# A change to a kernel

A Trainium2 kernel in raw Bass. Each change is traced through the code before it is run; then its result is given, and at the end why.

## The inputs

From the reference program:

~~~python
D_MODEL = 1024
BATCH = 1
SEQ = 512
DEPTH = 2
DEC_BATCH = 8
DEC_SEQ = 4
PAST_LEN = 2048
PAGE_SIZE = 128
N_META = 16
N_ATTN = (DEPTH + 1) // 2
N_SSM = DEPTH // 2
WINDOW = 128
BLOCK = WINDOW
HEAD_DIM = 128
ATTN_WIDTH = 2 * D_MODEL
N_HEADS = ATTN_WIDTH // HEAD_DIM
N_KV_HEADS = 4
GQA_GROUP = N_HEADS // N_KV_HEADS
ATTN_PROJ = ATTN_WIDTH + 2 * N_KV_HEADS * HEAD_DIM + ATTN_WIDTH
D_INNER = 2 * D_MODEL
SSM_HEAD_DIM = 64
SSM_HEADS = D_INNER // SSM_HEAD_DIM
D_STATE = 128
SSM_GROUPS = 4
CONV_W = 4
CONV_DIM = D_INNER + 2 * SSM_GROUPS * D_STATE
SSM_PROJ = D_INNER + CONV_DIM + SSM_HEADS
SSM_CHUNK = 128
EPS = 1e-6
kernel_name = "swa_sink_mamba2_interleaved_step"
_drawn_inputs = setup_inputs
def setup_inputs(seed: int = 0) -> dict:
    key = jax.random.key(seed)
    ks = jax.random.split(key, 24)
    f32 = jnp.float32
    w_buf = min(WINDOW, PAST_LEN)
    nrm = lambda k, shape, s=1.0: jax.random.normal(k, shape, f32) * s
    dt0 = jnp.exp(jax.random.uniform(ks[15], (N_SSM, SSM_HEADS), f32) * (math.log(0.1) - math.log(0.001)) + math.log(0.001))
    return {
        "x_prompt": nrm(ks[0], (BATCH, SEQ, D_MODEL)),
        "x_sample": nrm(ks[1], (DEC_BATCH, DEC_SEQ, D_MODEL)),
        "cache_k": nrm(ks[2], (N_ATTN, DEC_BATCH, w_buf, N_KV_HEADS, HEAD_DIM)),
        "cache_v": nrm(ks[3], (N_ATTN, DEC_BATCH, w_buf, N_KV_HEADS, HEAD_DIM)),
        "state_conv": nrm(ks[4], (N_SSM, DEC_BATCH, CONV_W - 1, CONV_DIM)),
        "state_ssm": nrm(ks[5], (N_SSM, DEC_BATCH, SSM_HEADS, SSM_HEAD_DIM, D_STATE), 0.1),
        "meta_tokens": nrm(ks[6], (N_META, D_MODEL)),
        "norm_w": 1.0 + nrm(ks[7], (DEPTH, D_MODEL), 0.02),
        "w_attn_in": nrm(ks[8], (N_ATTN, D_MODEL, ATTN_PROJ), D_MODEL ** -0.5),
        "q_norm_w": 1.0 + nrm(ks[9], (N_ATTN, HEAD_DIM), 0.02),
        "k_norm_w": 1.0 + nrm(ks[10], (N_ATTN, HEAD_DIM), 0.02),
        "attn_sinks": nrm(ks[11], (N_ATTN, N_HEADS), 0.5),
        "w_attn_out": nrm(ks[12], (N_ATTN, ATTN_WIDTH, D_MODEL), ATTN_WIDTH ** -0.5),
        "w_ssm_in": nrm(ks[13], (N_SSM, D_MODEL, SSM_PROJ), D_MODEL ** -0.5),
        "conv_w": nrm(ks[14], (N_SSM, CONV_W, CONV_DIM), CONV_W ** -0.5),
        "conv_b": nrm(ks[16], (N_SSM, CONV_DIM), 0.01),
        "dt_bias": dt0 + jnp.log(-jnp.expm1(-dt0)),
        "a_log": jnp.log(jax.random.uniform(ks[17], (N_SSM, SSM_HEADS), f32, 1.0, 16.0)),
        "d_skip": 1.0 + nrm(ks[18], (N_SSM, SSM_HEADS), 0.02),
        "ssm_norm_w": 1.0 + nrm(ks[19], (N_SSM, D_INNER), 0.02),
        "w_ssm_out": nrm(ks[20], (N_SSM, D_INNER, D_MODEL), D_INNER ** -0.5),
    }
def setup_inputs(seed=0):
    import zlib
    import numpy as np
    out = dict(_drawn_inputs(seed))
    spreads = {}
    factors = {'q_norm_w': 8.0,
     'attn_sinks': 64.0,
     'conv_b': 3.328,
     'd_skip': 15.302,
     'ssm_norm_w': 12.419}
    for name, (base, spread) in spreads.items():
        noise = np.random.default_rng([zlib.crc32(name.encode()), seed]).standard_normal(out[name].shape)
        drawn = base * np.exp(spread * noise) if base else spread * noise
        out[name] = __import__('jax').numpy.asarray(drawn.astype(out[name].dtype))
    for name, factor in factors.items():
        out[name] = (out[name] * factor).astype(out[name].dtype)
    return out
~~~

## The kernel

This version passes the check below. Parts that the changes do not touch are left out, as marked.

~~~python
from contextlib import ExitStack
import numpy as np
import concourse.bass as bass
from concourse import mybir
F32 = mybir.dt.float32
F32R = mybir.dt.float32r
ACT = mybir.ActivationFunctionType
ALU = mybir.AluOpType
P = 128
D_MODEL, SEQ, N_META, DEC_B, DEC_S = 1024, 512, 16, 8, 4
PROMPT = N_META + SEQ
SAMPLE = DEC_B * DEC_S
T = PROMPT + SAMPLE
HALF = T // 2
GROUPS = 4
HEADS = 4
WIDTH = HEADS * P
# ... lines 18 to 24 left out
UNITS = len(ORDER)
STAGES = 2 * GROUPS
HALO = 3
SEG = HALO + DEC_S
CONV_IN = HALO + PROMPT + DEC_B * SEG
# ... lines 30 to 39 left out
C_ID, C_MASK, C_CAUS, C_SMASK, C_LAST, C_BTOK, C_BEND, C_RESET, C_SATT = np.cumsum(
# ... lines 41 to 66 left out
def plan():
    slabs, halves = [], []
    def add(kind, stage, count, tiles_per_slab, first=0):
# ... lines 70 to 90 left out
def build(nc, x_prompt, x_sample, cache_k, cache_v, state_conv, state_ssm, meta_tokens, norm_w,
# ... lines 92 to 95 left out
    slab_no = {key: n for n, key in enumerate(slabs)}
# ... lines 97 to 135 left out
    with ctx:
# ... lines 137 to 195 left out
        xc = at("xc", [P, HEADS, T])
# ... lines 197 to 210 left out
        sT = [at(f"sT{i}", [P, WIDTH]) for i in range(2)]
# ... lines 212 to 216 left out
        last = at("last", [P, 3, P], offset=where["sT0"])
# ... lines 218 to 227 left out
        conv_tok = at("conv_tok", [24, 768], offset=where["xw"])
# ... lines 229 to 238 left out
        pS = ctx.enter_context(nc.psum_tensor("pS", [P, 2, 512], F32))
        pT_ = ctx.enter_context(nc.psum_tensor("pT_", [P, 2, 512], F32))
        pO = ctx.enter_context(nc.psum_tensor("pO", [P, 2, 512], F32))
        flat = lambda t: t[:, :, :].rearrange("p a b -> p (a b)")
        fS, fT, fO = flat(pS), flat(pT_), flat(pO)
        misc = pO[:, 1, :]
        def sem(name):
            return ctx.enter_context(nc.semaphore(name))
# ... lines 247 to 256 left out
        sqx_ready, ssx_done, rs_ready = sem("sqx_ready"), sem("ssx_done"), sem("rs_ready")
# ... lines 258 to 261 left out
        s_done, soft_a, exp_done, p_ready = sem("s_done"), sem("soft_a"), sem("exp_done"), sem("p_ready")
        t_done, pt_ready, pv_done, o_ready = sem("t_done"), sem("pt_ready"), sem("pv_done"), sem("o_ready")
        silu_ready, og_ready, og_hi, og_lo = sem("silu_ready"), sem("og_ready"), sem("og_hi"), sem("og_lo")
        dve_step, act_step = sem("dve_step"), sem("act_step")
# ... lines 266 to 269 left out
        ci_in, hal_tr, conv_done, act_ready = sem("ci_in"), sem("hal_tr"), sem("conv_done"), sem("act_ready")
# ... lines 271 to 273 left out
        ec_ready, yoff_read = sem("ec_ready"), sem("yoff_read")
# ... lines 275 to 278 left out
        seg_done, l_done, m_done = sem("seg_done"), sem("l_done"), sem("m_done")
        a_done, xw_done, b_done = sem("a_done"), sem("xw_done"), sem("b_done")
        st_done, d_done = sem("st_done"), sem("d_done")
        sn_in = [sem(f"sn_in{i}") for i in range(STATE_SLOTS)]
# ... lines 283 to 288 stand in the diff
        yt_done, yout_ready = sem("yt_done"), sem("yout_ready")
        y_out = [sem(f"y_out{i}") for i in range(2)]
        ident = cst[:, C_ID:C_ID + P]
        conv_wc = lambda tap, tile: par[:, tap * 24 + tile:tap * 24 + tile + 1]
# ... lines 293 to 315 left out
        def part_of(part):
            return slice(EARLY, T) if part else slice(0, EARLY)
        block = ctx.enter_context(nc.Block())
        @block.sync
        def _(sp):
# ... lines 321 to 324 left out
            def load_slabs(upto):
                while issued[0] < upto:
                    n = issued[0]
                    if n >= RAW_SLOTS:
                        sp.wait_ge(w_hi, n - RAW_SLOTS + 1)
                        sp.wait_ge(w_lo, n - RAW_SLOTS + 1)
                    dst = slab_view(raw[n % RAW_SLOTS], slabs[n][0])
                    for c0, w, src in slab_source(n):
                        sp.dma_start(dst[:, :, c0:c0 + w], src).then_inc(w_raw[n % RAW_SLOTS], 16)
                    issued[0] += 1
            load_slabs(2)
# ... lines 336 to 356 left out
            for s in range(GROUPS):
                load_slabs(slab_no[("gate", s, 1)] + 1)
# ... lines 359 to 368 left out
                load_slabs(slab_no[("gate", s, 1)] + 2)
# ... lines 370 to 377 left out
            load_slabs(slab_no[("x", GROUPS, 0)] + 1)
# ... lines 379 to 382 left out
            for g in range(GROUPS):
# ... lines 384 to 386 left out
                else:
                    sp.wait_ge(rs_ready, 2)
                for c0, w, d0 in ((g * WIDTH, WIDTH, 0), (2048 + g * P, P, WIDTH), (2560 + g * P, P, WIDTH + P)):
                    sp.dma_start(conv_tok[:, d0:d0 + w], sc[:, c0:c0 + w]).then_inc(ci_in, 16)
# ... lines 391 to 393 left out
                    u = DEC_B * g + b
                    if u >= STATE_SLOTS:
                        sp.wait_ge(sn_out[u % STATE_SLOTS], 16 * (u // STATE_SLOTS))
                    sp.dma_start(s_in[u % STATE_SLOTS][:, :, :], rows(state_ssm, b)).then_inc(sn_in[u % STATE_SLOTS], 16)
# ... lines 398 to 403 stand in the diff
                    load_slabs(slab_no[("x", s, 1)] + 1)
                    sp.wait_ge(a_ready, 1)
                    sp.dma_start(a_scratch, aT[:, :]).then_inc(a_out, 16)
                load_slabs(slab_no[("z", s, 1)] + 1)
# ... lines 408 to 412 left out
                load_slabs(slab_no[("z", s, 1)] + 2)
# ... lines 414 to 419 left out
                load_slabs(min(slab_no[("z", s, 1)] + 4, len(slabs)))
            sp.wait_ge(fs_ready, GROUPS)
            sp.dma_start(final_dst(GROUPS - 1), sT[0][:, :].rearrange("p (t n) -> p t n", t=HEADS)).then_inc(fs_out, 16)
# ... lines 423 to 438 left out
        def _(pool):
# ... lines 440 to 443 left out
            def split_lo(upto):
                while done[0] < upto:
# ... lines 446 to 450 left out
                    for c in range(0, m, LO_PIECE):
                        piece = slice(c, c + LO_PIECE)
                        ins = pool.tensor_tensor(w_lo_buf[n % LO_SLOTS][:, piece], raw[n % RAW_SLOTS][:, piece],
# ... lines 454 to 456 left out
            def decay_state(g, u):
                if u >= 2:
                    pool.wait_ge(b_done, UNITS * g + u + 1)
                    pool.wait_ge(st_done, 5 * g + u - 1)
                    k = ORDER[u] - 1
# ... lines 462 to 467 stand in the diff
                if k > 1:
                    pool.wait_ge(sx_ready, k - 1)
                first = sqx[0] if k == 1 else xsum
                pool.tensor_tensor(xsum[:, :], first[:, :], sqx[k % 2][:, :], ALU.add).then_inc(sx_ready, 1)
                if k == 5:
                    split_lo(slab_no[("dt", GROUPS, 0)] + 1)
            for g in range(GROUPS):
                s = GROUPS + g
                split_lo(slab_no[("z", s, 1)] + 1)
                for u, c in enumerate(ORDER):
                    n = LEN[c]
                    if u == (2 if g + 1 < GROUPS else 5):
                        split_lo(slab_no[("z", s, 1)] + 2)
# ... lines 481 to 484 left out
                        a_j = tok2[0:n, 1, c, SSM_H * g:SSM_H * (g + 1)].unsqueeze(2).to_broadcast([n, SSM_H, n])
                        pool.tensor_tensor(e, e, a_j, ALU.subtract).then_inc(seg_done, 1)
                    decay_state(g, u - 1)
# ... lines 488 to 493 stand in the diff
            done = [0]
            steps = [0]
            def link(ins):
                steps[0] += 1
                ins.then_inc(act_step, 1)
                act.wait_ge(act_step, steps[0])
            def split_hi(count=1):
                for _ in range(count):
# ... lines 502 to 506 left out
                    act.activation(w_hi_buf[n % HI_SLOTS][:, 0:m], raw[n % RAW_SLOTS][:, 0:m],
                                   ACT.Copy).then_inc(w_hi, 1)
# ... lines 509 to 511 left out
            act.dma_start(ident, consts[:, C_ID:C_ID + P]).then_inc(s_ident, 16)
# ... lines 513 to 529 left out
            def norm_scale(layer):
                act.wait_ge(ssx_done, layer + 1)
                v = rs[:, :].rearrange("p (h t) -> p h t", h=2)
                sums = pO[:, :, 0:HALF] if layer else fO[:, X_AT:X_AT + T].rearrange("p (h t) -> p h t", h=2)
                link(act.activation(v, sums, ACT.Ln, bias=eps[:, 0:1], scale=1.0 / D_MODEL))
                act.activation(v, v, ACT.Exp, scale=-0.5).then_inc(rs_ready, 1)
            act.wait_ge(par_tr, 1)
            act.activation(par[:, 0:122], misc[:, 0:122], ACT.Copy).then_inc(par_ready, 1)
            act.activation(par[:, 122:154], misc[:, 128:160], ACT.Copy).then_inc(par_ready, 1)
# ... lines 539 to 548 left out
            for k in range(KM):
                act.wait_ge(x_tr, k + 1)
                src = fS if k % 2 == 0 else fT
                act.activation(x[:, k, :], src[:, X_AT:X_AT + T], ACT.Copy).then_inc(x_ready, 1)
# ... lines 553 to 564 left out
            def exps(s, u):
                c, v = ORDER[u], UNITS * s + u
                n, cc = LEN[c], colsum(c)
                act.wait_ge(soft_a, v + 1)
# ... lines 569 to 580 left out
            def copy_pT(s, u):
# ... lines 582 to 585 left out
                if c == 5:
                    act.activation(pT[:, 0:1024], fT[:, :], ACT.Copy)
                    act.activation(pT[0:32, 1024:1152], misc[0:32, 64:192], ACT.Copy).then_inc(pt_ready, 1)
                elif c == 0:
                    act.activation(pT[0:16, 0:64], fT[0:16, 0:64], ACT.Copy).then_inc(pt_ready, 1)
                elif c == 1:
                    act.activation(pT[0:16, 0:512], fT[0:16, 0:512], ACT.Copy)
                    act.activation(pT[:, 512:1024], fT[:, 512:1024], ACT.Copy).then_inc(pt_ready, 1)
                else:
                    act.activation(pT[:, 0:1024], fT[:, :], ACT.Copy).then_inc(pt_ready, 1)
            def copy_o(s, u):
# ... lines 597 to 601 left out
                act.activation(o[:, :, COL[c]:COL[c] + n],
                               pO[:, 0, 0:4 * n].rearrange("p (h n) -> p h n", h=HEADS),
                               ACT.Copy).then_inc(o_ready, 1)
            for s in range(GROUPS):
# ... lines 606 to 627 left out
                act.activation(tok[0:32, 7, :], fT[0:32, 896:1024], ACT.Copy).then_inc(tok_ready, 1)
# ... lines 629 to 653 left out
                for h in range(HEADS):
                    act.wait_ge(og_ready, 4 * s + h + 1)
                    act.activation(og_hi1[:, h, :], gate[:, h, :], ACT.Copy).then_inc(og_hi, 1)
# ... lines 657 to 659 left out
            act.activation(aneg[:, :], aexp[:, :], ACT.Copy, scale=-1.0).then_inc(neg_a, 1)
# ... lines 661 to 669 left out
            link(act.activation(t2[:, :], t1[:, :], ACT.Abs))
            act.activation(t2[:, :], t2[:, :], ACT.Exp, scale=-1.0).then_inc(dt_e, 1)
            act.wait_ge(dt_u, 1)
            link(act.activation(t4[:, :], t3[:, :], ACT.Ln))
            act.activation(aT[:, :], t4[:, :], ACT.Exp, scale=-1.0).then_inc(dt_ln, 1)
            split_hi()
            def silu_conv(g, i):
# ... lines 677 to 680 left out
                dst = bc[:, i, :] if i < 2 else xc[:, i - 2, :]
                b = conv_bc(conv_tile(g, i))
                act.activation(dst[:, 0:PROMPT], cv[k % 2][:, 0:PROMPT], ACT.Silu, bias=b)
                act.activation(dst[:, PROMPT:T].rearrange("p (b s) -> p b s", b=DEC_B),
                               cv[k % 2][:, PROMPT + HALO:CONV_IN].rearrange("p (b s) -> p b s", s=SEG)[:, :, 0:DEC_S],
                               ACT.Silu, bias=b).then_inc(act_ready, 1)
            def skip(g):
# ... lines 688 to 692 left out
                for t in range(HEADS):
                    act.activation(y[:, t, :], xc[:, t, :], ACT.Copy,
# ... lines 695 to 706 left out
            def load_ec(g, u):
# ... lines 708 to 710 left out
                elif g:
                    act.wait_ge(d_done, 5 * (g - 1) + u + 2)
                src = a_scratch[SSM_H * g:SSM_H * (g + 1), COL[c]:COL[c] + P].rearrange("(t e) n -> e t n", e=2)
# ... lines 714 to 719 stand in the diff
                    act.activation(y_hi[:, t, part_of(part)], z[:, t, part_of(part)], ACT.Copy).then_inc(og_hi, 1)
            for g in range(GROUPS):
                s = GROUPS + g
                silu_conv(g, 0)
                if g:
                    high_y(g - 1, 0)
# ... lines 726 to 731 stand in the diff
                if g:
                    split_hi()
                silu_conv(g, 3)
                split_hi(1 if g else 2)
                silu_conv(g, 4)
# ... lines 737 to 742 left out
                act.activation(conv_new[:, :], fT[0:27, 0:768], ACT.Copy).then_inc(cn_new, 1)
                exp_tables()
                if g == 0:
                    act.wait_ge(last_ready, 1)
                    act.activation(ealast[:, :, :].rearrange("p c h -> p (c h)"),
                                   last[:, 0:2, :].rearrange("p a b -> p (a b)")[:, 0:160], ACT.Exp)
                    act.activation(dec_s[:, :, :].rearrange("p t b -> p (t b)"), last[:, 2, :], ACT.Exp)
                    act.activation(ea_s[:, :, :].rearrange("p t b -> p (t b)"), pO[:, 0, :], ACT.Exp)
# ... lines 751 to 765 left out
                for b in range(DEC_B):
                    ins = act.activation(bmask[:, b, :], b_parts[:, :].bitcast(F32), ACT.Copy,
                                         scale=cst[0:STACK, C_BTOK + b:C_BTOK + b + 1])
                ins.then_inc(bmask_ready, 1)
                for b in range(DEC_B):
# ... lines 771 to 781 left out
                    act.activation(sT[b % 2][:, :], pO[:, b % 2, :], ACT.Copy).then_inc(sT_ready, 1)
# ... lines 783 to 795 left out
                def square_y(part):
                    for t in range(HEADS):
                        act.wait_ge(yz_ready, 8 * g + 4 * part + t + 1)
                        act.activation(xc[:, t, part_of(part)], z[:, t, part_of(part)], ACT.Square).then_inc(sqy_ready, 1)
                def scale_y(part):
                    act.wait_ge(ssy_done, 2 * g + part + 1)
                    v = rg[:, part_of(part)]
                    n = T - EARLY if part else EARLY
                    link(act.activation(v, pS[:, part, 0:n], ACT.Ln, bias=eps[:, 0:1], scale=1.0 / WIDTH))
                    act.activation(v, v, ACT.Exp, scale=-0.5).then_inc(rg_ready, 1)
# ... lines 806 to 809 left out
                if g + 1 < GROUPS:
                    split_hi()
                else:
                    high_y(g, 0)
# ... lines 814 to 821 stand in the diff
                if t >= 2:
                    act.wait_ge(y_out[t % 2], 32 * (t // 2))
                src = fS if t % 2 == 0 else fT
                act.activation(yout[t % 2][:, 0:4, :].rearrange("p c d -> p (c d)"), src[:, 0:512], ACT.Copy)
                act.activation(yout[t % 2][0:32, 4, :], src[0:32, 512:640], ACT.Copy).then_inc(yout_ready, 1)
        @block.tensor
        def _(pe):
            def project(kind, s, tile, half):
                j = half_no[(kind, s, tile, half)]
                per = per_slab[kind]
                n = slab_no[(kind, s, tile // per)]
                if tile % per == 0 and half == 0:
                    pe.wait_ge(w_hi, n + 1)
                    pe.wait_ge(w_lo, n + 1)
                if j >= 2:
                    pe.wait_ge(p_evac, j - 1)
                hi = slab_view(w_hi_buf[n % HI_SLOTS], kind)
                lo = slab_view(w_lo_buf[n % LO_SLOTS], kind)
                cols = slice((tile % per) * P, (tile % per + 1) * P)
                tk = slice(half * HALF, (half + 1) * HALF)
                if kind == "out":
                    depth = HEADS
                    a_hi, a_lo = (og_hi1, og_lo1) if s < GROUPS else (y_hi, y_lo)
                else:
                    depth = KM
                    a_hi, a_lo = h_hi, h_lo
                dst = pp[:, j % 2, 0:HALF]
                for k in range(depth):
                    if kind == "out":
                        if tile == 0 and (half == 0 or s >= GROUPS):
                            done = 4 * s if s < GROUPS else 4 * GROUPS + 8 * (s - GROUPS) + 4 * half
                            pe.wait_ge(og_hi, done + k + 1)
                            pe.wait_ge(og_lo, done + k + 1)
                    elif (kind, s) == ("dt", GROUPS) and half == 0:
                        pe.wait_ge(h_ready, KM + k + 1)
                    pe.matmul(dst, hi[:, k, cols], a_hi[:, k, tk], start=(k == 0), stop=False)
                    pe.matmul(dst, hi[:, k, cols], a_lo[:, k, tk], start=False, stop=False)
                    mm = pe.matmul(dst, lo[:, k, cols], a_hi[:, k, tk], start=False, stop=(k == depth - 1))
                mm.then_inc(p_done, 1)
            def tile_of(kind, s, tile):
                for half in range(2):
                    project(kind, s, tile, half)
            def sum_tokens():
                for c in SQUARE_ORDER:
                    n = LEN[c]
                    pe.wait_ge(tsq_ready, SQUARE_ORDER.index(c) + 1)
                    mm = pe.matmul(fO[:, X_AT + COL[c]:X_AT + COL[c] + n], ssum[0:n, c:c + 1].to_broadcast([n, P]),
                                   ident[0:n, 0:n], start=True, stop=True)
# ... lines 870 to 876 left out
            def first_tile():
                hi, lo = slab_view(w_hi_buf[0], "kv"), slab_view(w_lo_buf[0], "kv")
                tk = [slice(half * HALF, (half + 1) * HALF) for half in range(2)]
# ... lines 880 to 898 left out
            pe.transpose(misc[:, 128:160], partok[0:32, 1, :], ident[0:32, 0:32]).then_inc(par_tr, 1)
# ... lines 900 to 921 left out
            def scores(s, u):
# ... lines 923 to 928 left out
                if v:
                    pe.wait_ge(soft_a, v)
# ... lines 931 to 986 left out
            for s in range(GROUPS):
# ... lines 988 to 994 left out
                if s:
                    pe.wait_ge(soft_a, UNITS * s)
# ... lines 997 to 1017 left out
                pe.transpose(fT[0:32, 896:1024], kT[:, PROMPT:T], ident).then_inc(tok_tr, 1)
                if s == 0:
                    pe.wait_ge(rs_ready, 1)
# ... lines 1021 to 1048 left out
            def part_a(g, u):
# ... lines 1050 to 1052 left out
                if u == 0:
                    pe.wait_ge(act_ready, 6 * (g + 1))
                    if g:
                        pe.wait_ge(fs_ready, g)
# ... lines 1057 to 1065 left out
            def start_states(g, fill):
# ... lines 1067 to 1074 left out
                for pair in range(DEC_B // 2):
                    for b in (2 * pair, 2 * pair + 1):
# ... lines 1077 to 1082 left out
                        else:
                            pe.wait_ge(d_done, 5 * g)
                            pe.wait_ge(st_done, 5 * g)
                        for t in range(HEADS):
                            mm = pe.transpose(pO[:, b % 2, t * P:(t + 1) * P], s_in[w % STATE_SLOTS][:, t, :], ident)
                        mm.then_inc(str_done, 1)
                    for i in range(2):
# ... lines 1090 to 1094 left out
                        for t in (2 * i, 2 * i + 1):
                            mm = pe.matmul(pS[:, i, (t % 2) * 256:(t % 2 + 1) * 256], x_parts[:, t * P:(t + 1) * P],
                                           bmask[:, 2 * pair:2 * pair + 2, :], start=True, stop=True)
                        mm.then_inc(outer_done, 1)
                    if pair in fill:
                        project("z", GROUPS + g, *fill[pair])
                    y_of(2 * pair)
                    y_of(2 * pair + 1)
            def part_b(g, u):
# ... lines 1104 to 1120 left out
                if c:
                    pe.wait_ge(st_done, 5 * g + u - 1)
                    if u >= 3:
                        pe.wait_ge(yoff_read, 4 * g + u - 2)
                    for t in range(HEADS):
                        pe.matmul(pO[:, 1, t * P:(t + 1) * P], state[:, t * P:(t + 1) * P], bc[:, 1, cols],
                                  start=True, stop=True)
                if u == 1:
                    pe.wait_ge(sT_ready, DEC_B * (g + 1))
# ... lines 1130 to 1139 stand in the diff
                pe.wait_ge(rg_ready, 2 * (g + 1))
                for t in range(HEADS):
                    mm = pe.transpose(pS[:, 1, t * P:(t + 1) * P], state[:, t * P:(t + 1) * P], ident)
                mm.then_inc(fs_tr, 1)
            for g in range(GROUPS):
                s = GROUPS + g
                if g == 0:
# ... lines 1147 to 1167 stand in the diff
                    for i, src in enumerate((dtT, aT)):
                        for c in range(6):
                            mm = pe.transpose(pS[0:LEN[c], 1, i * 192 + c * 32:i * 192 + c * 32 + 32],
                                              src[:, COL[c]:COL[c] + LEN[c]], ident[0:32, 0:32])
                    mm.then_inc(dt_tr, 1)
                project("x", s, 2, 1)
                project("x", s, 3, 0)
                if g == 0:
                    pe.wait_ge(dt_tok, 3)
                    pe.wait_ge(decin_ready, 1)
                    pe.matmul(pS[:, 1, 0:128], ident[:, P - 1:P].to_broadcast([P, P]),
                              tok2[:, 1, 1:5, :], start=True, stop=True)
                    pe.matmul(pS[:, 1, 128:160], ident[0:16, 15:16].to_broadcast([16, P]),
                              tok2[0:16, 1, 0, :], start=True, stop=True)
                    pe.matmul(pS[0:32, 1, 160:192], cst[0:32, C_LAST:C_LAST + 32], tok2[0:32, 1, 5, :],
                              start=True, stop=True)
                    pe.wait_ge(rs_ready, 2)
                    for i in range(2):
                        pe.matmul(pO[64 * i:64 * i + 64, 0, :], ones[0:32, 0:64], ea_in[:, i, :, :],
                                  start=True, stop=True)
                    for i in range(2):
                        mm = pe.matmul(pS[64 * i:64 * i + 64, 1, 256:384], ones[0:32, 0:64],
                                       dec_in[:, i, :, :], start=True, stop=True)
                    mm.then_inc(last_done, 1)
                project("x", s, 3, 1)
                if g:
                    for t in range(8):
                        tile_of("out", s - 1, t)
                part = [(t, half) for t in range(4) for half in range(2)]
                project("z", s, *part.pop(0))
# ... lines 1198 to 1202 left out
                for i in range(6):
                    mm = pe.transpose(fT[0:27, i * P:(i + 1) * P], cn[:, i, :], ident)
                mm.then_inc(cn_tr, 1)
                part_a(g, 0)
                project("z", s, *part.pop(0))
                start_states(g, {pair: part.pop(0) for pair in fill_pairs(g)})
                part_b(g, 0)
                part_a(g, 1)
                project("z", s, *part.pop(0))
                for u in range(2, UNITS):
                    part_a(g, u)
                    part_b(g, u - 1)
                    if part:
                        project("z", s, *part.pop(0))
                    elif g + 1 < GROUPS:
                        project("bc", s + 1, 0, u - 4)
# ... lines 1219 to 1227 stand in the diff
                dst = fS if t % 2 == 0 else fT
                if t == 0:
                    pe.wait_ge(fs_ready, GROUPS)
                if t == 1:
# ... lines 1232 to 1234 left out
                for c in range(1, 5):
                    pe.transpose(dst[:, (c - 1) * P:c * P], x[:, t, COL[c]:COL[c] + P], ident)
                pe.transpose(dst[0:32, 512:640], x[:, t, PROMPT:T], ident).then_inc(yt_done, 1)
            for t in range(8):
                tile_of("out", STAGES - 1, t)
# ... lines 1240 to 1245 left out
        def _(dve):
            steps = [0]
            def link(ins):
                steps[0] += 1
                ins.then_inc(dve_step, 1)
                dve.wait_ge(dve_step, steps[0])
            def split_x(layer, k):
                link(dve.tensor_scalar(h_hi[:, k, :], x[:, k, :], norm_c(layer, k), None, ALU.mult))
# ... lines 1254 to 1259 left out
            def scaled(dst, kind, s, tile, parts=(0, 1)):
                for half in parts:
                    tk = slice(half * HALF, (half + 1) * HALF)
                    dve.tensor_tensor(dst[:, tk], bank(kind, s, tile, half), rs[:, tk],
                                      ALU.mult).then_inc(p_evac, 1)
            def add_out(s, tile):
                for half in range(2):
                    tk = slice(half * HALF, (half + 1) * HALF)
                    dve.tensor_tensor(x[:, tile, tk], x[:, tile, tk], bank("out", s, tile, half),
                                      ALU.add).then_inc(p_evac, 1)
# ... lines 1270 to 1273 left out
            dve.wait_ge(rs_ready, 1)
            def soft_max(s, u):
# ... lines 1276 to 1302 left out
                dve.tensor_tensor(ds[0:n, b, 0:w], sink, msk[0:n, 0:w], ALU.subtract).then_inc(soft_a, 1)
# ... lines 1304 to 1314 left out
            for s in range(GROUPS):
# ... lines 1316 to 1329 left out
                def evac_gate():
                    t, half = rest.pop(0)
                    tk = slice(half * HALF, (half + 1) * HALF)
# ... lines 1333 to 1370 left out
            for k in (KM - 2, KM - 1):
                dve.wait_ge(sqx_ready, k + 1)
                dve.wait_ge(sx_ready, k - 1)
                dve.tensor_tensor(xsum[:, :], xsum[:, :], sqx[k % 2][:, :], ALU.add).then_inc(sx_ready, 1)
            dve.wait_ge(rs_ready, 2)
            dve.memset(rb[0][:, 0:HALO], 0.0)
            dve.memset(rb[1][:, 0:HALO], 0.0)
            link(dve.memset(rb[2][:, 0:HALO], 0.0))
            dve.wait_ge(s_late, 64)
            dve.wait_ge(p_done, tile_done("dt", GROUPS, 0))
            for half in range(2):
                tk = slice(half * HALF, (half + 1) * HALF)
                link(dve.tensor_tensor(t1[:, tk], bank("dt", GROUPS, 0, half)[0:32], rs[0:32, tk], ALU.mult))
                dve.tensor_scalar(t1[:, tk], t1[:, tk], dtb[:, :], None, ALU.add).then_inc(p_evac, 1)
            def dt_first():
                dve.wait_ge(dt_e, 1)
                link(dve.tensor_scalar(t3[:, :], t2[:, :], 1.0, None, ALU.add))
                dve.tensor_scalar(dtT[:, :], t3[:, :], -1.0, None, ALU.add).then_inc(dt_u, 1)
            def dt_second():
                dve.wait_ge(dt_u, 1)
                link(dve.tensor_tensor(dtT[:, :], t2[:, :], dtT[:, :], ALU.subtract))
                dve.wait_ge(dt_ln, 1)
                link(dve.tensor_tensor(dtT[:, :], dtT[:, :], aT[:, :], ALU.mult))
            def dt_third():
                link(dve.tensor_tensor(dtT[:, :], dtT[:, :], t4[:, :], ALU.add))
                link(dve.scalar_tensor_tensor(dtT[:, :], t1[:, :], 0.0, dtT[:, :], ALU.max, ALU.add))
                dve.wait_ge(neg_a, 1)
                link(dve.tensor_scalar(t1[:, :], dtT[:, :], aneg[:, :], None, ALU.mult))
                dve.tensor_tensor_scan(aT[:, :], cst[0:32, C_RESET:C_RESET + T], t1[:, :], 0.0,
                                       ALU.mult, ALU.add).then_inc(a_ready, 1)
            def conv_in(g, i, half):
                r = rb[i % 3]
                kind, tile = ("bc", i) if i < 2 else ("x", i - 2)
                new = r[:, HALO + PROMPT:CONV_IN].rearrange("p (b s) -> p b s", s=SEG)
                b = bank(kind, GROUPS + g, tile, half)
                if half == 0:
                    if 6 * g + i >= 3:
                        dve.wait_ge(conv_done, 6 * g + i - 2)
                    dve.tensor_tensor(r[:, HALO:HALO + HALF], b, rs[:, 0:HALF], ALU.mult).then_inc(p_evac, 1)
                    return
                m = PROMPT - HALF
                dve.tensor_tensor(r[:, HALO + HALF:HALO + PROMPT], b[:, 0:m], rs[:, HALF:PROMPT], ALU.mult)
                dve.tensor_tensor(new[:, :, HALO:SEG], b[:, m:HALF].rearrange("p (b s) -> p b s", b=DEC_B),
                                  rs[:, PROMPT:T].rearrange("p (b s) -> p b s", b=DEC_B),
                                  ALU.mult).then_inc(p_evac, 1)
            def conv_tap(g, i, tap):
                k = 6 * g + i
                r, w, ct = rb[i % 3], cv[k % 2], conv_tile(g, i)
                if tap == 0:
# ... lines 1420 to 1426 stand in the diff
                    if i == 0 and g:
                        dve.wait_ge(cn_tr, g)
                    dve.tensor_copy(cn[:, at_, 0:HALO], r[:, PROMPT:PROMPT + HALO])
                    dve.tensor_copy(cn[:, at_, HALO:27].rearrange("p (b s) -> p b s", b=DEC_B), new[:, :, DEC_S:SEG])
                    link(dve.tensor_scalar(w[:, 0:CONV_OUT], r[:, 0:CONV_OUT], conv_wc(0, ct), None, ALU.mult))
                    return
                ins = dve.scalar_tensor_tensor(w[:, 0:CONV_OUT], r[:, tap:tap + CONV_OUT], conv_wc(tap, ct),
                                               w[:, 0:CONV_OUT], ALU.mult, ALU.add)
                if tap < 3:
                    link(ins)
# ... lines 1437 to 1441 left out
            def conv_last(g):
                i, k = 5, 6 * g + 5
                r, w, ct = rb[i % 3], cv[k % 2], conv_tile(g, i)
                new = r[:, HALO + PROMPT:CONV_IN].rearrange("p (b s) -> p b s", s=SEG)
                def taps(c0, c1):
                    ins = dve.tensor_scalar(w[:, c0:c1], r[:, c0:c1], conv_wc(0, ct), None, ALU.mult)
                    for tap in range(1, 4):
                        link(ins)
                        ins = dve.scalar_tensor_tensor(w[:, c0:c1], r[:, tap + c0:tap + c1], conv_wc(tap, ct),
                                                       w[:, c0:c1], ALU.mult, ALU.add)
# ... lines 1452 to 1458 stand in the diff
                dve.wait_ge(p_evac, half_no[("x", GROUPS + g, 3, 1)] + 1)
                dve.tensor_copy(cn[:, 3, 0:HALO], r[:, PROMPT:PROMPT + HALO])
                dve.tensor_copy(cn[:, 3, HALO:27].rearrange("p (b s) -> p b s", b=DEC_B), new[:, :, DEC_S:SEG])
                taps(HALF, CONV_OUT).then_inc(conv_done, 1)
# ... lines 1463 to 1470 left out
            def prepare(g, u):
# ... lines 1472 to 1480 left out
                if c == 5:
                    dve.tensor_copy(b_parts[32:64, :], pS[0:n, 0, P:2 * P])
                    link(dve.tensor_copy(b_parts[0:32, :], pS[0:n, 0, P:2 * P]))
                    dve.tensor_tensor(b_parts[64:96, :], pS[0:n, 0, P:2 * P], b_parts[0:32, :].bitcast(F32),
                                      ALU.subtract).then_inc(b_ready, 1)
                    link(dve.tensor_tensor(dtw[:, :], tok2[0:n, 0, c, hs], wend[0:n, c, hs], ALU.mult))
                    link(dve.tensor_tensor(heads(xw[0:n, b, :], n), heads(pS[0:n, 1, :], n), per_head(dtw[:, :], n),
                                           ALU.mult))
                    dve.tensor_copy(x_parts[64:96, :], xw[0:n, b, :])
                    link(dve.tensor_copy(x_parts[0:32, :], xw[0:n, b, :]))
                    dve.tensor_tensor(x_parts[32:64, :], xw[0:n, b, :], x_parts[0:32, :].bitcast(F32), ALU.subtract)
                    dve.tensor_tensor(cbm[0:n, b, 0:n], pS[0:n, 0, 0:n], mask, ALU.mult)
                    dve.tensor_tensor(heads(xdt[0:n, b, :], n), heads(pS[0:n, 1, :], n),
                                      per_head(tok2[0:n, 0, c, hs], n), ALU.mult).then_inc(xw_done, 1)
                    return
                if c:
                    dve.tensor_tensor(cbm[0:n, b, 0:n], pS[0:n, 0, 0:n], mask, ALU.mult)
                dve.tensor_copy(btok[0:n, b, :], pS[0:n, 0, P:2 * P])
                link(dve.tensor_tensor(heads(xdt[0:n, b, :], n), heads(pS[0:n, 1, :], n),
# ... lines 1500 to 1510 left out
            def new_state(g, u):
# ... lines 1512 to 1515 left out
                if c == 0:
                    if g:
                        dve.wait_ge(fs_tr, g)
                    dve.tensor_copy(state[:, :], pO[:, 0, :]).then_inc(st_done, 1)
                    return
                dve.wait_ge(decayed, 4 * g + u - 1)
                dve.tensor_tensor(state[:, :], state[:, :], pO[:, 0, :], ALU.add).then_inc(st_done, 1)
            def add_skip(g, u):
# ... lines 1524 to 1529 left out
                if c == 5:
# ... lines 1531 to 1534 left out
                    dve.tensor_tensor(y[:, :, cols], y[:, :, cols], y_start[:, :, :], ALU.add).then_inc(d_done, 1)
# ... lines 1536 to 1538 left out
                dve.tensor_tensor(e, e, of(pO[:, 1, :]), ALU.mult).then_inc(yoff_read, 1)
                dve.wait_ge(yoff_read, 4 * g + u - 1)
                link(dve.tensor_tensor(e, e, of(pT_[:, v % 2, :]), ALU.add))
                dve.tensor_tensor(y[:, :, cols], y[:, :, cols], e, ALU.add).then_inc(d_done, 1)
            def gate_y(g, part):
                dve.wait_ge(d_done, 5 * (g + 1) - 1 + part)
                tk = part_of(part)
                for t in range(HEADS):
                    dve.wait_ge(silu_ready, 4 * (GROUPS + g) + t + 1)
                    dve.tensor_tensor(z[:, t, tk], z[:, t, tk], y[:, t, tk], ALU.mult).then_inc(yz_ready, 1)
            def norm_y(g, part):
                tk = part_of(part)
                dve.wait_ge(rg_ready, 2 * g + part + 1)
                dve.wait_ge(yz_ready, 8 * g + 4 * part + 4)
# ... lines 1553 to 1555 left out
            def low_y(g, part):
                tk, done = part_of(part), 8 * g + 4 * part
# ... lines 1558 to 1562 left out
            for g in range(GROUPS):
# ... lines 1564 to 1612 left out
                if g == 0:
# ... lines 1614 to 1619 left out
                    for i in range(2):
# ... lines 1621 to 1623 left out
                        ins = dve.tensor_tensor(dec_in[:, i, :, :], a_s.unsqueeze(2).to_broadcast([32, 16, DEC_B]),
# ... lines 1625 to 1637 left out
                part = [(t, half) for t in range(4) for half in range(2)]
                def evac_z():
                    t, half = part.pop(0)
                    tk = slice(half * HALF, (half + 1) * HALF)
                    dve.tensor_tensor(z[:, t, tk], bank("z", s, t, half), rs[:, tk], ALU.mult).then_inc(p_evac, 1)
# ... lines 1643 to 1648 left out
                for pair in range(DEC_B // 2):
                    for i in range(2):
                        dve.wait_ge(outer_done, DEC_B * g + 2 * pair + i + 1)
                        for b in (2 * pair, 2 * pair + 1):
                            for t in (2 * i, 2 * i + 1):
                                st = s_in[(DEC_B * g + b) % STATE_SLOTS][:, t, :]
                                c0 = (t % 2) * 256 + (b % 2) * P
                                ins = dve.scalar_tensor_tensor(st, st, dec_s[:, 4 * g + t, b:b + 1],
# ... lines 1657 to 1708 left out
~~~

## The check

Each version is built for the chip and then run in the instruction-level simulator with its race detector on. The run must end, and the outputs must be finite and agree with the reference within bounds. A version can fail by a data race, a semaphore race, a deadlock, NaN or inf, wrong values, a read of memory that it has not written, or a refusal by the build. The simulator fills memory that was never written with NaN and refuses most reads of bytes that still belong to an earlier tile.

## Change 1, to the kernel above

~~~diff
--- before.py
+++ after.py
@@ -283,6 +283,7 @@
         sn_out = [sem(f"sn_out{i}") for i in range(STATE_SLOTS)]
         str_done, sT_ready, outer_done, sn_done, yo_done = (
             sem(n) for n in ("str_done", "sT_ready", "outer_done", "sn_done", "yo_done"))
+        sqy_sum, ysum_ready = sem("sqy_sum"), sem("ysum_ready")
         yz_ready, sqy_ready, ssy_done, rg_ready, yn_ready = (
             sem(n) for n in ("yz_ready", "sqy_ready", "ssy_done", "rg_ready", "yn_ready"))
         fs_tr, fs_ready, fs_out = sem("fs_tr"), sem("fs_ready"), sem("fs_out")
@@ -398,6 +399,7 @@
                 for b in range(STATE_SLOTS):
                     load_state(b)
                 if g:
+                    load_slabs(slab_no[("out", s - 1, 0)] + 1)
                     sp.wait_ge(fs_ready, g)
                     sp.dma_start(final_dst(g - 1), sT[0][:, :].rearrange("p (t n) -> p t n", t=HEADS)).then_inc(fs_out, 16)
                 if g == 0:
@@ -462,6 +464,12 @@
                     st = state[:, :].rearrange("p (e d) -> p e d", e=SSM_H)
                     by = ealast[:, k, SSM_H * g:SSM_H * (g + 1)].unsqueeze(2).to_broadcast([P, SSM_H, 64])
                     pool.tensor_tensor(st, st, by, ALU.mult).then_inc(decayed, 1)
+            def add_squares(g, part):
+                tk = part_of(part)
+                pool.wait_ge(sqy_ready, 8 * g + 4 * part + 4)
+                pool.tensor_tensor(xc[:, 0:2, tk], xc[:, 0:2, tk], xc[:, 2:4, tk], ALU.add).then_inc(sqy_sum, 1)
+                pool.wait_ge(sqy_sum, 2 * g + part + 1)
+                pool.tensor_tensor(xc[:, 0, tk], xc[:, 0, tk], xc[:, 1, tk], ALU.add).then_inc(ysum_ready, 1)
             split_lo(slab_no[("out", GROUPS - 1, 1)] + 1)
             for k in range(1, KM - 2):
                 pool.wait_ge(sqx_ready, k + 1)
@@ -488,6 +496,9 @@
                     if u == 4 and g + 1 < GROUPS:
                         split_lo(slab_no[("z", s, 1)] + 3)
                 decay_state(g, UNITS - 1)
+                if g + 1 < GROUPS:
+                    for part in range(2):
+                        add_squares(g, part)
             split_lo(len(slabs))
         @block.scalar
         def _(act):
@@ -714,6 +725,9 @@
                 for i in range(2):
                     act.dma_start(ec[u % 2][64 * i:64 * i + 64, :, :],
                                   src[i].partition_broadcast(64)).then_inc(ec_in[u % 2], 16)
+            def keep_state(g):
+                act.wait_ge(fs_tr, g + 1)
+                act.activation(sT[0][:, :], pS[:, 1, :], ACT.Copy).then_inc(fs_ready, 1)
             def high_y(g, part):
                 for t in range(HEADS):
                     act.wait_ge(yn_ready, 8 * g + 4 * part + t + 1)
@@ -726,6 +740,7 @@
                     split_hi()
                 silu_conv(g, 1)
                 if g:
+                    keep_state(g - 1)
                     high_y(g - 1, 1)
                     split_hi()
                 silu_conv(g, 2)
@@ -814,8 +829,8 @@
                 scale_y(1)
                 if g + 1 == GROUPS:
                     high_y(g, 1)
-                act.wait_ge(fs_tr, g + 1)
-                act.activation(sT[0][:, :], pS[:, 1, :], ACT.Copy).then_inc(fs_ready, 1)
+                if g + 1 == GROUPS:
+                    keep_state(g)
             assert done[0] == len(slabs), (done[0], len(slabs))
             for t in range(KM):
                 act.wait_ge(yt_done, t + 1)
@@ -1130,10 +1145,14 @@
                 pe.matmul(pO[:, 0, :], btok[0:n, v % 2, :], xw[0:n, v % 2, :], start=True, stop=True).then_inc(b_done, 1)
             def sum_y(g, part):
                 tk = part_of(part)
-                for t in range(HEADS):
-                    pe.wait_ge(sqy_ready, 8 * g + 4 * part + t + 1)
+                last = g + 1 == GROUPS
+                for t in range(HEADS if last else 1):
+                    if last:
+                        pe.wait_ge(sqy_ready, 8 * g + 4 * part + t + 1)
+                    else:
+                        pe.wait_ge(ysum_ready, 2 * g + part + 1)
                     mm = pe.matmul(pS[:, part, 0:T - EARLY if part else EARLY], ones[:, :], xc[:, t, tk],
-                                   start=(t == 0), stop=(t == HEADS - 1))
+                                   start=(t == 0), stop=(not last or t == HEADS - 1))
                 mm.then_inc(ssy_done, 1)
             def final_state(g):
                 pe.wait_ge(st_done, 5 * (g + 1))
@@ -1147,21 +1166,24 @@
                     tile_of("bc", s, 0)
                 pe.wait_ge(ci_in, 48 * (g + 1))
                 if g:
-                    pe.wait_ge(rg_ready, 2 * g - 1)
+                    pe.wait_ge(yoff_read, 4 * g)
                 else:
-                    pe.wait_ge(soft_a, UNITS * GROUPS)
+                    pe.wait_ge(rs_ready, 2)
                 for i in range(6):
-                    mm = pe.transpose(pS[:, 0, i * 24:(i + 1) * 24], conv_tok[:, i * P:(i + 1) * P], ident[0:24, 0:24])
+                    mm = pe.transpose(pO[:, 1, i * 24:(i + 1) * 24], conv_tok[:, i * P:(i + 1) * P], ident[0:24, 0:24])
                 mm.then_inc(hal_tr, 1)
                 if g == 0:
                     tile_of("bc", s, 1)
                 project("x", s, 0, 0)
                 if g:
-                    sum_y(g - 1, 1)
+                    sum_y(g - 1, 0)
                 project("x", s, 0, 1)
                 if g:
+                    sum_y(g - 1, 1)
+                project("x", s, 1, 0)
+                if g:
                     final_state(g - 1)
-                tile_of("x", s, 1)
+                project("x", s, 1, 1)
                 project("x", s, 2, 0)
                 if g == 0:
                     pe.wait_ge(a_ready, 1)
@@ -1219,9 +1241,10 @@
                 if g + 1 < GROUPS:
                     project("bc", s + 1, 1, 0)
                 part_b(g, UNITS - 1)
-                sum_y(g, 0)
                 if g + 1 < GROUPS:
                     project("bc", s + 1, 1, 1)
+                else:
+                    sum_y(g, 0)
             sum_y(GROUPS - 1, 1)
             def result(t):
                 pe.wait_ge(p_evac, tile_done("out", STAGES - 1, t))
@@ -1420,7 +1443,7 @@
                     new = r[:, HALO + PROMPT:CONV_IN].rearrange("p (b s) -> p b s", s=SEG)
                     dve.wait_ge(hal_tr, g + 1)
                     at_ = [4, 5][i] if i < 2 else i - 2
-                    link(dve.tensor_copy(new[:, :, 0:HALO], pS[:, 0, at_ * 24:(at_ + 1) * 24].rearrange(
+                    link(dve.tensor_copy(new[:, :, 0:HALO], pO[:, 1, at_ * 24:(at_ + 1) * 24].rearrange(
                         "p (b s) -> p b s", b=DEC_B)))
                     if k >= 2:
                         dve.wait_ge(act_ready, k - 1)
@@ -1452,7 +1475,7 @@
                     return ins
                 conv_in(g, i, 0)
                 dve.wait_ge(act_ready, k - 1)
-                dve.tensor_copy(new[:, :, 0:HALO], pS[:, 0, 3 * 24:4 * 24].rearrange("p (b s) -> p b s", b=DEC_B))
+                dve.tensor_copy(new[:, :, 0:HALO], pO[:, 1, 3 * 24:4 * 24].rearrange("p (b s) -> p b s", b=DEC_B))
                 dve.wait_ge(p_evac, half_no[("x", GROUPS + g, 3, 0)] + 1)
                 taps(0, HALF)
                 conv_in(g, i, 1)
~~~

### Trace

1. The hunks in order.
 - Two semaphores, `sqy_sum` and `ysum_ready`, are added.
 - SP loads slab `("out", s - 1, 0)` before waiting for `fs_ready`.
 - Pool gains `add_squares`, an in-place sum over the heads of `xc`.
 - Pool calls it for both parts at the end of groups 0, 1 and 2, before the next group's `split_lo`.
 - ACT's copy `pS[:, 1, :]` to `sT[0]` becomes `keep_state`. For groups 0 to 2 it runs in the next group after `silu_conv(g, 1)`; for group 3 it stays in place.
 - `sum_y` uses one matmul on head 0 for groups 0 to 2, and four for group 3.
 - The halo transposes move from `pS` bank 0 to `pO` bank 1, with new waits: `yoff_read` 4g, or `rs_ready` 2 for g = 0.
 - PE order becomes x(0,0), sum_y part 0, x(0,1), sum_y part 1, x(1,0), final_state, x(1,1).
 - `sum_y(g, 0)` after `part_b` remains for the last group only.
 - Two DVE halo reads follow to `pO` bank 1.

2. Counts. `square_y` posts 4 per part and 8 per group. Pool waits `8 * g + 4 * part + 4`: 4, 8 for g = 0; 12, 16 for g = 1; 20, 24 for g = 2. `sqy_sum` and `ysum_ready` each rise once per part, so the waits `2 * g + part + 1` run 1 to 6 and all are met. In group 3, PE waits for 25 to 28, then 29 to 32, as before. `ssy_done` still rises once per part, 8 in total, matching `scale_y`.

3. The Pool arithmetic. The first add gives x0+x2 and x1+x3 in heads 0 and 1; the second gives all four in head 0. The Trainium skill's GPSIMD page says consecutive Pool instructions are no barrier between the Q7 cores. Here `pool.wait_ge(sqy_sum, 2 * g + part + 1)` separates the dependent adds anyway. Shapes `[P, 2, n]` agree and all operands are in SBUF. The single matmul has `start=(t == 0)` true and `stop=(not last or ...)` true. The value equals the former sum apart from fp32 rounding. Closed.

4. Can the next `silu_conv(g+1, 2)` overwrite `xc` too early? ACT ends group g with `scale_y(1)`, which waits for `ssy_done` 2g+2. PE posts that after waiting for `ysum_ready` 2g+2, which Pool posts after both its adds for part 1. Part 0 is covered the same way, and the PE reads end before `ssy_done`. All former readers are therefore ordered before ACT's next write. Closed.

5. `pO` bank 1 before the halo write. The last reader in the previous group is DVE, `dve.tensor_tensor(e, e, of(pO[:, 1, :]), ALU.mult).then_inc(yoff_read, 1)`. PE's own guard, `if u >= 3` with `4 * g + u - 2`, is 4g+3 at u = 5. So the last yoff increment of that group is 4g+4, or 4g in the next group's numbering. PE waits for exactly that. ACT's `sT` copies from that bank were completed before `part_b` at u = 1 (`sT_ready`). For g = 0, ACT's layer-1 `norm_scale` reads `pO[:, :, 0:HALF]` in a linked Ln, and the following Exp posts `rs_ready` 2.

6. Does the g = 0 wait for `rs_ready` 2 hang? PE must already have issued the sum behind `ssx_done` 2. Before these transposes PE runs `tile_of("bc", s, 0)`, whose second half needs the evacuation of an earlier dt half. DVE does that evacuation after `dve.wait_ge(rs_ready, 2)`. The old order therefore had that dependency ahead of the halo work too. Closed.

7. `pO` bank 1 during the halo's life. Before `part_a(g, 0)` the printed PE writes go to `pp`, `pS`, `fT` and `pO` bank 0 (the `ea_in` matmuls). Bank 0 and bank 1 do not collide. The next bank 1 write is `start_states` with b = 1, after `part_a(g, 0)` waits for `act_ready` 6(g+1). The sixth silu needs the last convolution, hence the last halo copy. DVE's first read waits for `hal_tr`. A cross-engine collision is excluded, and six 24-column transposes fill columns 0 to 143, all that is read.

8. `pS` banks. `sum_y` part 0 in bank 0 follows the finished `part_b(g, 5)`, past DVE's preparation. Halos no longer sit in that bank, so delaying part 0 is safe. `final_state` writes bank 1 after `rg_ready` 2(g+1), beyond ACT's read of the sum. ACT's late copy ends at `fs_ready` g, for which `part_a(g, 0)` waits before writing bank 1. `act_ready` 6(g+1) also lies beyond both scale reads. Closed.

9. `sT[0]` and `state`. PE's earlier matmul reads of `sT[0]` precede `fs_tr` g, for which `keep_state` waits. SP's DMA follows `fs_ready` g. The guard before the next overwrite, on `fs_out`, lies in left-out lines. `state` is first overwritten in the next group after `dve.wait_ge(fs_tr, g)`, so the later transpose is protected.

10. Does SP deadlock on the later `fs_ready`? ACT does one `split_hi()` before `keep_state`. A stage has one bc, two x, two z and two out slabs. Working back from the final assert with two unseen splits in the last group, that early split would be out slab 0. The unseen split count makes this inferential. The added load supplies that slab before SP blocks, and x slab 0, which PE needs up to `final_state`, is loaded by the earlier `+ 4` bound. The second split comes after `keep_state`, when SP is free again. Closed as far as printed.

11. Can `scale_y(0)` hang, since part 0 now waits behind x(0,0)? PE needs x slab 0 in hi and lo. Lo is made at u = 4 by `split_lo(... + 3)`. By the count in step 10, the `split_hi` between `scale_y(0)` and `scale_y(1)` is x slab 1, and slab 0 is split earlier. Slab 1 serves tiles 2 and 3, after both sums. Pool delays lo of slab 1 until `add_squares`, which needs only squares, not slab 1. No cycle is visible.

12. DVE is the remaining risk. x(0,0) needs bc(1,0) evacuated, and x(1,0) needs x(0,0) evacuated. If DVE ran `norm_y(g-1, 0)` before the former, or waited in `low_y(g-1, 1)` for `high_y` before the latter, a cycle would form. The DVE body, lines 1564 to 1612, is left out, so neither order is shown. Up to i = 3 the printed convolution needs only silu results of two tiles earlier, which ACT supplies before `keep_state`.

13. The evidence supports a pass. The riskiest new access is the halo write in `pO` bank 1, closed by `pe.wait_ge(yoff_read, 4 * g)`. The most plausible failure is a hang through the unseen DVE order; races, reuse and values close on printed waits, apart from the `fs_out` guard of step 9. The forecast is that the version passes.

Verdict before the run: it passes the check (chance of passing: 77 in 100).

### Result

The version passed the check. It also gave the right result on a Trainium2 chip.

## Why change 1 passed

A near version failed with a data race:

~~~text
PsumBankConflict: PSUM bank conflict (core 0): PE WRITE(pO) and the earlier DVE READ(pO) both use PSUM bank 6, partitions 0-31, and nothing orders them: the earlier instruction is DVE instruction #696 and engine PE is only synchronized with DVE instructions through #693.
Prior Instruction I-11606 : DVE TensorCopy wait:S[hal_tr]>=1 out=[dt.float32@rb1_112_set+531:[[587, 128], [7, 8], [1, 3]]] in=[dt.float32@pO_set+48:[[1024, 128], [1, 24]]]  update:S[dve_step]++1
[cut]
~~~

From that version to this one:

~~~diff
--- before.py
+++ after.py
@@ -741,7 +741,7 @@
                 silu_conv(g, 1)
                 if g:
+                    keep_state(g - 1)
                     high_y(g - 1, 1)
                     split_hi()
-                    keep_state(g - 1)
                 silu_conv(g, 2)
                 if g:
@@ -1167,9 +1167,9 @@
                 pe.wait_ge(ci_in, 48 * (g + 1))
                 if g:
-                    pe.wait_ge(st_done, 5 * g)
+                    pe.wait_ge(yoff_read, 4 * g)
                 else:
                     pe.wait_ge(rs_ready, 2)
                 for i in range(6):
-                    mm = pe.transpose(pO[:, 0, i * 24:(i + 1) * 24], conv_tok[:, i * P:(i + 1) * P], ident[0:24, 0:24])
+                    mm = pe.transpose(pO[:, 1, i * 24:(i + 1) * 24], conv_tok[:, i * P:(i + 1) * P], ident[0:24, 0:24])
                 mm.then_inc(hal_tr, 1)
                 if g == 0:
@@ -1444,5 +1444,5 @@
                     dve.wait_ge(hal_tr, g + 1)
                     at_ = [4, 5][i] if i < 2 else i - 2
-                    link(dve.tensor_copy(new[:, :, 0:HALO], pO[:, 0, at_ * 24:(at_ + 1) * 24].rearrange(
+                    link(dve.tensor_copy(new[:, :, 0:HALO], pO[:, 1, at_ * 24:(at_ + 1) * 24].rearrange(
                         "p (b s) -> p b s", b=DEC_B)))
                     if k >= 2:
@@ -1476,5 +1476,5 @@
                 conv_in(g, i, 0)
                 dve.wait_ge(act_ready, k - 1)
-                dve.tensor_copy(new[:, :, 0:HALO], pO[:, 0, 3 * 24:4 * 24].rearrange("p (b s) -> p b s", b=DEC_B))
+                dve.tensor_copy(new[:, :, 0:HALO], pO[:, 1, 3 * 24:4 * 24].rearrange("p (b s) -> p b s", b=DEC_B))
                 dve.wait_ge(p_evac, half_no[("x", GROUPS + g, 3, 0)] + 1)
                 taps(0, HALF)
~~~

It holds because the halo now sits in a bank that no printed PE instruction writes while DVE still needs it. `mm = pe.transpose(pO[:, 1, i * 24:(i + 1) * 24], ...)` fills it. DVE drains it tile by tile, long after `hal_tr`. The next printed bank 1 write is in `start_states`, after `part_a(g, 0)` has waited for `act_ready` 6(g+1), so after every halo copy. Bank 1's older reader is closed by `pe.wait_ge(yoff_read, 4 * g)`.

The near version used `pO[:, 0, ...]`. Its message names a DVE copy waiting for `hal_tr` >= 1 at `pO` offset 48, into `rb1`. Since 48 = 2 * 24 and 4 % 3 = 1, that is group 0, i = 4, x tile 2. The PE write is not printed. It is likely the first of `pe.matmul(pO[64 * i:64 * i + 64, 0, :], ones[0:32, 0:64], ea_in[:, i, :, :], ...)`, which group 0 issues after `project("x", s, 3, 0)`. PE was synchronized with DVE only through #693, and the read is #696.

The deciding rule is the message's: PE and DVE use one PSUM bank and nothing orders them. The Trainium skill's PSUM page also says such pairs collide on the same bank and quadrant. With the halo in bank 1, the `ea_in` write to bank 0 no longer meets it.

The trace in hindsight. The forecast was right. Step 7 decided it: it separates the `ea_in` matmuls in bank 0 from the halo in bank 1 and finds the next bank 1 write behind `act_ready`. Step 5 closes the older bank 1 reader. The counts recompute: Pool waits 4, 8, 12, 16, 20, 24; six 24-column pieces reach column 143; `yoff_read` ends a group at 4g+4. Step 10 guessed two unseen splits, step 11 leaned on that guess, and steps 9 and 12 met left-out lines for `fs_out` and the DVE order. The pass settles the hang doubts of steps 10 to 12 for this schedule, though not the guessed slab identity.

To carry over. When a PSUM scratch region that is read late and piecemeal moves to another bank, list every write to the new bank, one-off first-group work included, until the last piece is read, and check the bank's previous readers before the first write.
